# A change to a kernel

A Trainium2 kernel in raw Bass. Each change is traced through the code before it is run; then its result is given, and at the end why.

## The inputs

From the reference program:

~~~python
D_MODEL = 1024
BATCH = 1
SEQ = 2048
DEPTH = 1
MIX_WIDTH = D_MODEL
GLA_HEADS = 4
GLA_DV = (MIX_WIDTH // 2) // GLA_HEADS
GLA_DK = GLA_DV // 2
GLA_GATE_RANK = 16
GLA_GATE_NORM = 16.0
GLA_CHUNK = 16
RET_HEADS = 4
RET_DK = (MIX_WIDTH // 2) // RET_HEADS
RET_DV = RET_DK
RET_CHUNK = 128
ROPE_BASE = 10000.0
N_EXPERTS = 32
TOP_K = 4
D_EXPERT = D_MODEL
SWIGLU_LIMIT = 7.0
SWIGLU_ALPHA = 1.702
EPS = 1e-6
GLA_QK = GLA_HEADS * GLA_DK
GLA_VW = GLA_HEADS * GLA_DV
RET_QK = RET_HEADS * RET_DK
RET_VW = RET_HEADS * RET_DV
MIX_IN = 2 * GLA_QK + 2 * GLA_VW + GLA_GATE_RANK + 2 * RET_QK + 2 * RET_VW
kernel_name = 'hymba_gla_retnet_moe_adaln'
_drawn_inputs = setup_inputs
def setup_inputs(seed: int = 0) -> dict:
    key = jax.random.key(seed)
    ks = jax.random.split(key, 24)
    f32 = jnp.float32
    L, D, E, F = DEPTH, D_MODEL, N_EXPERTS, D_EXPERT
    nrm = lambda k, shape, fan: jax.random.normal(k, shape, f32) * (fan ** -0.5)
    x = jax.random.normal(ks[0], (BATCH, SEQ, D), f32)
    c = jax.random.normal(ks[1], (BATCH, D), f32)
    positions = (jnp.arange(SEQ, dtype=jnp.int32)[None, :]
                 + jax.random.randint(ks[2], (BATCH, 1), 0, 1024, dtype=jnp.int32))
    return {
        'x': x,
        'c': c,
        'positions': positions,
        'w_ada': nrm(ks[3], (L, D, 6 * D), D),
        'b_ada': 0.02 * jax.random.normal(ks[4], (L, 6 * D), f32),
        'norm1': 1.0 + 0.05 * jax.random.normal(ks[5], (L, D), f32),
        'w_in': nrm(ks[6], (L, D, MIX_IN), D),
        'w_gk2': nrm(ks[7], (L, GLA_GATE_RANK, GLA_QK), GLA_GATE_RANK),
        'b_gk': 0.1 * jax.random.normal(ks[8], (L, GLA_QK), f32),
        'gla_onorm': 1.0 + 0.05 * jax.random.normal(ks[9], (L, GLA_DV), f32),
        'ret_onorm': 1.0 + 0.05 * jax.random.normal(ks[10], (L, RET_DV), f32),
        'w_out': nrm(ks[11], (L, MIX_WIDTH, D), MIX_WIDTH),
        'norm2': 1.0 + 0.05 * jax.random.normal(ks[12], (L, D), f32),
        'w_router': nrm(ks[13], (L, D, E), D),
        'b_router': 0.01 * jax.random.normal(ks[14], (L, E), f32),
        'w_gu': nrm(ks[15], (L, E, D, 2 * F), D),
        'b_gu': 0.02 * jax.random.normal(ks[16], (L, E, 2 * F), f32),
        'w_down': nrm(ks[17], (L, E, F, D), F),
        'b_down': 0.02 * jax.random.normal(ks[18], (L, E, D), f32),
        'norm_f': 1.0 + 0.05 * jax.random.normal(ks[19], (D,), f32),
    }
def setup_inputs(seed=0):
    import zlib
    import numpy as np
    out = dict(_drawn_inputs(seed))
    spreads = {}
    factors = {'b_router': 2.673, 'b_gu': 6.905, 'b_down': 8.0}
    for name, (base, spread) in spreads.items():
        noise = np.random.default_rng([zlib.crc32(name.encode()), seed]).standard_normal(out[name].shape)
        drawn = base * np.exp(spread * noise) if base else spread * noise
        out[name] = __import__('jax').numpy.asarray(drawn.astype(out[name].dtype))
    for name, factor in factors.items():
        out[name] = (out[name] * factor).astype(out[name].dtype)
    return out
~~~

## The kernel

This version passes the check below. Parts that the changes do not touch are left out, as marked.

~~~python
from contextlib import ExitStack
import numpy as np
import concourse.bass as bass
from concourse import mybir
P = 128
F32 = mybir.dt.float32
F32R = mybir.dt.float32r
I32 = mybir.dt.int32
ALU = mybir.AluOpType
ACT = mybir.ActivationFunctionType
AX_X = mybir.AxisListType.X
D = 1024
S = 2048
NT = S // P
KD = D // P
N = 512
# ... lines 17 to 33 left out
PIECES = 4
SK = KD // PIECES
# ... lines 36 to 61 left out
    def __call__(self, ins, wait=True):
# ... lines 63 to 68 left out
def split_product(nc, out, act_hi, act_lo, w_hi, w_lo, first, last):
    nc.tensor.matmul(out, act_hi, w_hi, start=first, stop=False)
    nc.tensor.matmul(out, act_hi, w_lo, start=False, stop=False)
    return nc.tensor.matmul(out, act_lo, w_hi, start=False, stop=last)
# ... lines 73 to 89 left out
def pieces_of(raw):
    return raw[:].rearrange("p a s n -> p (a s) n").rearrange("p (r s) n -> p r s n", s=SK)
def expert_piece(A, expert, n):
    c, rows = n // PIECES, slice(n % PIECES * SK, (n % PIECES + 1) * SK)
# ... lines 94 to 129 left out
def phase_modulation(nc, k, A, keep):
# ... lines 131 to 144 left out
    acc = k.ps("acc", [P, 2, N])
# ... lines 146 to 162 left out
    with nc.Block() as block:
# ... lines 164 to 210 left out
        def _(dve):
# ... lines 212 to 222 left out
            def evacuate(n):
# ... lines 224 to 228 left out
                nc.vector.tensor_tensor(out[:, cols], acc[:, n % 2], b[:, n * N:(n + 1) * N], ALU.add).then_inc(acc_read, 1)
# ... lines 230 to 255 left out
        def _(pe):
# ... lines 257 to 260 left out
            for n in range(FIRST):
# ... lines 262 to 266 left out
                for s in range(KD):
                    if s % HK == 0:
                        pe.wait_ge(w_in[n][s // HK], 16)
                    mm = nc.tensor.matmul(acc[:, n % 2], silu_rep[:, s], w[:, n, s], start=(s == 0), stop=(s == KD - 1))
                mm.then_inc(acc_full, 1)
def phase_projection(nc, k, A, keep):
# ... lines 273 to 276 left out
    whi, wlo = (k.sb(n, [P, 2, KD, N], F32R) for n in ("w_hi", "w_lo"))
# ... lines 278 to 289 left out
    MODS, PIECES = 4, 2
# ... lines 291 to 299 left out
    acc = k.ps("acc", [P, 2, N])
    racc = k.ps("racc", [P, N])
    sq_done, dve_step, h_ready, t_done, hi_done, lo_done = k.sems(
        "sq_done dve_step h_ready t_done hi_done lo_done")
# ... lines 304 to 310 left out
    with nc.Block() as block:
# ... lines 312 to 359 left out
        def _(act):
# ... lines 361 to 363 left out
            def split_hi(g):
# ... lines 365 to 367 left out
                for q in range(QUARTERS):
                    rows = slice(q * QROWS, (q + 1) * QROWS)
                    nc.scalar.copy(whi[:, g % 2, rows], raw[:, g % 2, rows]).then_inc(whi_done, 1)
# ... lines 371 to 378 left out
            def h_hi(half, i):
# ... lines 380 to 382 left out
                for b in range(2):
                    nc.scalar.copy(hhi[:, 4 * b:4 * b + 4, i], tp[:, i % 2, 4 * b:4 * b + 4]).then_inc(hi_done, 1)
            def evacuate(half, c, i):
                act.wait_ge(mm_done, (half * NC_IN + c) * HT + i + 2)
                act.wait_ge(out_done[i % 2], ((half * NC_IN + c) * (HT // 2) + i // 2 + 1) * 16)
                if c in (C_Q, C_K):
                    scale = keep["xi_zeta"][:, 0:RH] if c == C_Q else keep["xi_zeta"][:, RH:2 * RH]
                    for h in range(RH):
                        cols = slice(h * RDK, (h + 1) * RDK)
                        ins = nc.scalar.activation(stage[:, i % 2, cols], acc[:, i % 2, cols], ACT.Identity,
                                                   scale=scale[:, h:h + 1])
                    ins.then_inc(acc_read, 1)
                else:
                    nc.scalar.activation(stage[:, i % 2], acc[:, i % 2],
# ... lines 397 to 443 left out
        def _(dve):
            step = Steps(dve, dve_step)
            post = Steps(dve, post_step, HT * (2 * 6 + 2))
            def split_lo(g, quarters=range(QUARTERS)):
                if g >= 2:
                    dve.wait_ge(mm_done, (g - 1) * HT + 1)
                for q in quarters:
                    rows = slice(q * QROWS, (q + 1) * QROWS)
                    dve.wait_ge(whi_done, g * QUARTERS + q + 1)
                    nc.vector.tensor_tensor(wlo[:, g % 2, rows], raw[:, g % 2, rows], whi[:, g % 2, rows],
                                            ALU.subtract).then_inc(wlo_done, 1)
            def make_h(half, i):
# ... lines 456 to 458 left out
                last = nc.vector.scalar_tensor_tensor(out=x[:, s], in0=x[:, s], scalar=rinv[:, s:s + 1],
# ... lines 460 to 462 left out
            def h_lo(half, i):
                for b in range(2):
                    dve.wait_ge(hi_done, (half * HT + i) * 2 + b + 1)
                    nc.vector.tensor_tensor(hlo[:, 4 * b:4 * b + 4, i], tp[:, i % 2, 4 * b:4 * b + 4],
                                            hhi[:, 4 * b:4 * b + 4, i], ALU.subtract).then_inc(lo_done, 1)
# ... lines 468 to 539 left out
        def _(pe):
            pe.sem_inc(mm_done, 1)
            pe.sem_inc(lo_done, 4)
            pe.sem_inc(acc_read, 2)
            pe.sem_inc(r_read, 1)
            def transposes(half, i):
                pe.wait_ge(h_ready, half * HT + i + 1)
                pe.wait_ge(lo_done, (half * HT + i) * 2 + 2)
# ... lines 548 to 551 left out
            for half in range(2):
                for c in range(NC_IN):
# ... lines 554 to 556 left out
                    for i in range(HT):
                        if c == 0 and 0 < i < HT - 1:
                            transposes(half, i + 1)
                        if c == 0:
                            pe.wait_ge(lo_done, (half * HT + i) * 2 + 6)
                        pe.wait_ge(acc_read, (half * NC_IN + c) * HT + i + 1)
                        for s in range(KD):
# ... lines 564 to 569 left out
                            mm = split_product(nc, acc[:, i % 2], hhi[:, s, i], hlo[:, s, i], whi[:, g % 2, s],
                                               wlo[:, g % 2, s], s == 0, s == KD - 1)
# ... lines 572 to 577 left out
                    for b in range(2 if c == 0 else 0):
# ... lines 579 to 581 left out
                        for s in range(KD):
                            for h in (hhi, hlo):
                                mm = nc.tensor.matmul(racc[:], rank[:, s], h[:, s, t0:t0 + HT // 2],
                                                      start=(s == 0 and h is hhi), stop=(s == KD - 1 and h is hlo))
# ... lines 586 to 614 left out
    R = k.sb("ret_state", [P, RH, RDK])
# ... lines 616 to 1000 left out
def routing_programs(nc, k, A, keep):
# ... lines 1002 to 1032 left out
    acc, tp, tq = k.ps("acc", [P, 2, N]), k.ps("tp", [P, KD, P]), k.ps("tq", [P, KD, P])
# ... lines 1034 to 1108 left out
    def scalar(act):
        act.sem_inc(h2_out, 16)
        load_ln_exp(nc)
        def first_weights_hi(n):
            act.wait_ge(first_in, RAW * 16)
            nc.scalar.copy(first[:, 0, n * SK:(n + 1) * SK], raw[:, n]).then_inc(first_hi, 1)
# ... lines 1115 to 1158 left out
    def vector(dve):
# ... lines 1160 to 1172 left out
        def first_weights_lo(n):
            dve.wait_ge(first_hi, n + 1)
            rows = slice(n * SK, (n + 1) * SK)
# ... lines 1176 to 1181 left out
        def residual(t, u, j, c):
# ... lines 1183 to 1185 left out
            nc.vector.tensor_tensor(x2[:, u, cols], acc[:, c], x[:, u, cols], ALU.add).then_inc(ev["x2" if c else "x2a"], 1)
# ... lines 1187 to 1308 left out
    def tensor(pe):
# ... lines 1310 to 1316 left out
        def product(t, u, c, s0=0, s1=KD):
# ... lines 1318 to 1320 left out
            for s in range(s0, s1):
                at = c * GH + s % GH
                mm = split_product(nc, acc[:, c], ohi[:, u, s], olo[:, u, s], w_hi[:, s // GH, at], w_lo[:, s // GH, at],
# ... lines 1324 to 1352 left out
            nc.tensor.matmul(sm[:, E:2 * E], const("before"), mask[:], start=True, stop=True)
# ... lines 1354 to 1369 left out
        transposed(1, 1, 0)
        product(0, 0, 0, 2, KD)
        product(0, 0, 1)
        pe.wait_ge(setup_dma, 9 * 16)
        pe.wait_ge(bd_lo, 1)
        for_tiles(pe, step)
        pe.wait_ge(table_ready, 1)
        nc.tensor.transpose(wt[0:E, 0:P], groups[:], ident)
        nc.tensor.transpose(wt[0:E, P:2 * P], tiles[:], ident).then_inc(table_t, 1)
        pe.wait_ge(table_ready, 2)
        nc.tensor.matmul(sm[:, 0:E], gT[:], const("causal")[0:E, 0:E], start=True, stop=True)
        nc.tensor.matmul(sm[:, E:2 * E], tT[:], const("before")[0:E, 0:E], start=True, stop=True).then_inc(table_t, 1)
        pe.wait_ge(table_step, 1)
        for f in range(FIELDS):
            mm = nc.tensor.matmul(wt[0:1, f * (NG + 2):(f + 1) * (NG + 2)], table[:, f:f + 1], ident[:, 0:NG + 2],
                                  start=True, stop=True)
        mm.then_inc(table_t, 1)
    return sync, gpsimd, scalar, vector, tensor
def expert_programs(nc, k, A, keep):
    const = keep["const"]
    NCH, NGU = 6, 4
    raw = pieces_of(keep["raw"])
    whi, wlo = ([keep["first"][:, part], keep["split"][:, part]] for part in range(2))
    ahi, alo = (k.sb(n, [P, GT, KD, P], F32R) for n in ("a_hi", "a_lo"))
    bias = k.sb("bias", [P, 2 * D])
    g2 = k.sb("g2", [P, D])
    xs = k.sb("rows", [P, GT, D])
    xhi, xlo = (keep["split"][:, part].rearrange("p s n -> p (s n)").rearrange("p (t s n) -> p t s n", t=GT, s=KD)
                for part in (2, 3))
    gu = k.sb("gate_up", [P, 2, N])
    act_row = k.sb("act_row", [P, GT, N])
    rec = k.sb("rec", [P, PLACES, 2], I32)
    next_token, token, share = k.sb("next_token", [P, GT], I32), k.sb("token", [P, GT], I32), k.sb("share", [P, GT])
    table = k.sb("table", [1, FIELDS * (NG + 2)], I32)
    word = k.sb("word", [1, NG + 1], I32)
    acc = k.ps("acc", [P, 5, N])
    tx = k.ps("tx", [P, 2, 4, P])
    ta = k.ps("ta", [P, 4, P])
    (word_set, rec_in, g2_in, g2_set, bias_in, hi_done, lo_done, mm_done, read_done, sg_done, act_done,
     ta_done, ahi_done, alo_done, tx_done, xhi_done, xlo_done, rows_in, y_out0, y_out1, clip_step, wait_carrier,
     sg_set, word_step, next_set, token_set, share_set, rest_in) = k.sems(
         "word_set rec_in g2_in g2_set bias_in hi_done lo_done mm_done read_done sg_done act_done "
         "ta_done ahi_done alo_done tx_done xhi_done xlo_done rows_in y_out0 y_out1 clip_step wait_carrier "
         "sg_set word_step next_set token_set share_set rest_in")
    rows_left, LEFT = keep["rows_left"], 5
    y_out = [y_out0, y_out1]
    mm_piece = [k.sem(f"mm_piece{j}") for j in range(PIECES - 1)] + [mm_done]
    raw_in = [k.sem(f"raw_in{s}") for s in range(RAW)]
    gu_b = A["b_gu"].rearrange("o e n -> (o e) n")
    MOST_GATE = SIG * LIMIT / (1.0 + np.exp(-SIG * LIMIT))
    def weighted_at(c, t):
        return gu[:, 1] if c == NGU + 1 and t == 0 else act_row[:, t]
    def bank(c, t):
        return c % 2 if t == 0 else t + 1
    def column(c):
        return (c % 2) * D + (c // 2) * N
    EXPERT, TILES, BEFORE, PLACE, COUNT, TOTAL = range(FIELDS)
    WORD = 1 << 23
    def field(eng, g, f, most):
        return eng.value_load(table[0:1, bass.ds(g * FIELDS + f, 1)], min_val=0, max_val=most)
    def load_word(eng, g):
        return eng.value_load(word[0:1, bass.ds(g, 1)], min_val=0, max_val=WORD - 1)
    def tiles_in(w):
        return w & 7
    def place_in(w):
        return (w >> 14).with_bounds(min_val=0, max_val=PLACES - GT)
    class Group:
        def __init__(self, eng, g):
            self.word = load_word(eng, g)
            self.T = tiles_in(self.word)
            self.nT = (self.word >> 3) & 7
            self.before = (self.word >> 6) & 255
            self.g = g
        def chunk_tile(self, c, t):
            return self.before * NCH + self.T * c + (t + 2)
        def chunks_before(self, c):
            return self.before * NCH + self.T * c + 1
        def pair_tile(self, q, t):
            return self.before * 2 + self.T * q + (t + 2)
        def landed(self, tiles):
# ... lines 1450 to 1455 stand in the diff
        sp.sem_inc(lo_done, RAW + PIECES)
        sp.sem_inc(read_done, 1)
        sp.wait_ge(rows_in, 16)
        sp.dma_start(g2[:], keep["mods"][:, 3]).then_inc(g2_in, 16)
        sp.wait_ge(word_set, 1)
        sp.wait_ge(rows_in, tiles_in(load_word(sp, 0)) * 16)
        sp.sem_inc(wait_carrier, 1)
        count = field(sp, 0, COUNT, NG)
        with sp.Fori(0, NG) as g:
            with sp.If(count > g):
                G = Group(sp, g)
                expert = field(sp, g, EXPERT, E - 1)
                def load(n, of):
                    sp.wait_ge(lo_done, G.pieces(n - RAW + 1))
                    sp.dma_start(raw[:, n % RAW], expert_piece(A, of, n % (PIECES * NCH))).then_inc(raw_in[n % RAW], 16)
                sp.wait_ge(act_done, G.before * 2 + 1)
                sp.dma_start(bias[:], gu_b[bass.ds(expert, 1), :].rearrange("o n -> (o n)").partition_broadcast(P)
                             ).then_inc(bias_in, 16)
                for n in range(RAW, PIECES * NCH):
                    load(n, expert)
                next_expert = field(sp, g + 1, EXPERT, E - 1)
                with sp.If(G.nT > 0):
                    for n in range(PIECES * NCH, PIECES * NCH + RAW):
                        load(n, next_expert)
                sp.nop()
    def gpsimd(pool):
        for s in (ta_done, alo_done, act_done):
            pool.sem_inc(s, 1)
        pool.sem_inc(tx_done, 1)
        def fetch_rows(g, T, place, start=0):
            if not start:
                nc.gpsimd.tensor_copy(next_token[:], rec[:, bass.ds(place, GT), 0]).then_inc(next_set, 1)
                pool.wait_ge(next_set, g + 1)
                pool.sem_inc(wait_carrier, 1)
            for t in range(start, GT):
                with pool.If(T > t):
                    pool.indirect_dma_start(out=xs[:, t], out_offset=None, in_=keep["h2"],
                                            in_offset=bass.IndirectOffsetOnAxis(ap=next_token[:, t:t + 1], axis=0)
                                            ).then_inc(rows_in, 16)
        pool.wait_ge(rec_in, 16)
        nc.gpsimd.tensor_copy(next_token[:], rec[:, 0:GT, 0]).then_inc(next_set, 1)
        pool.wait_ge(next_set, 1)
        pool.sem_inc(wait_carrier, 1)
        pool.indirect_dma_start(out=xs[:, 0], out_offset=None, in_=keep["h2"],
                                in_offset=bass.IndirectOffsetOnAxis(ap=next_token[:, 0:1], axis=0)).then_inc(rows_in, 16)
        pool.wait_ge(rows_in, 16)
        pool.wait_ge(word_set, 1)
        fetch_rows(0, tiles_in(load_word(pool, 0)), 0, start=1)
        for half in range(2):
            pool.dma_start(keep["y"][half][S:S + 1, 0:NG + 1].bitcast(I32), word[:]).then_inc(y_out[half], 16)
        pool.wait_ge(rest_in, 16)
        count, total = field(pool, 0, COUNT, NG), field(pool, 0, TOTAL, NG * GT)
        with pool.Fori(0, NG) as g:
            with pool.If(count > g):
                G = Group(pool, g)
                place, nplace = place_in(G.word), place_in(load_word(pool, g + 1))
                with pool.If(G.nT > 0):
                    pool.wait_ge(tx_done, G.before + G.T + 1)
                    pool.sem_inc(wait_carrier, 1)
                    fetch_rows(g + 1, G.nT, nplace)
                for half in range(2):
                    pool.wait_ge(y_out[half], G.landed(0))
                    pool.sem_inc(wait_carrier, 1)
                nc.gpsimd.tensor_copy(token[:], rec[:, bass.ds(place, GT), 0]).then_inc(token_set, 1)
                nc.gpsimd.tensor_copy(share[:], rec[:].bitcast(F32)[:, bass.ds(place, GT), 1]).then_inc(share_set, 1)
                pool.wait_ge(token_set, g + 1)
                pool.sem_inc(wait_carrier, 1)
                for c in (NGU, NGU + 1):
                    for t in range(GT):
                        with pool.If(G.T > t):
                            pool.wait_ge(read_done, G.chunk_tile(c, t))
                            pool.sem_inc(wait_carrier, 1)
                            pool.indirect_dma_start(
                                out=keep["y"][c - NGU],
                                out_offset=bass.IndirectOffsetOnAxis(ap=token[:, t:t + 1], axis=0),
                                in_=weighted_at(c, t), in_offset=None, compute_op=ALU.add).then_inc(y_out[c - NGU], 16)
        for half in range(2):
            pool.wait_ge(y_out[half], total * 16 + 16)
    def scalar(act):
        act.wait_ge(rows_left, LEFT)
# ... lines 1536 to 1539 left out
        for s in mm_piece:
            act.sem_inc(s, 1)
        def weights_hi(g, n, freed):
            act.wait_ge(raw_in[n % RAW], (g * (PIECES * NCH // RAW) + n // RAW + 1) * 16)
            c, j = n // PIECES, n % PIECES
            act.wait_ge(mm_piece[j], freed)
            nc.scalar.copy(whi[c % 2][:, j * SK:(j + 1) * SK], raw[:, n % RAW]).then_inc(hi_done, 1)
# ... lines 1547 to 1557 left out
        with act.Fori(0, NG) as g:
            with act.If(count > g):
# ... lines 1560 to 1564 left out
                def gate(q, t):
                    act.wait_ge(read_done, G.chunk_tile(2 * q, t))
# ... lines 1567 to 1573 left out
                for n in range(PIECES, 2 * PIECES + PIECES // 2):
                    if n % 2 == 0 and n // 2 - 1 < GT:
                        own_rows_hi(n // 2 - 1)
                    weights_hi(g, n, G.chunks_before(n // PIECES - 1))
# ... lines 1578 to 1582 left out
                for n in range(2 * PIECES + PIECES // 2, 4 * PIECES):
                    weights_hi(g, n, G.chunks_before(n // PIECES - 1))
# ... lines 1585 to 1587 left out
                for n in range(4 * PIECES, 4 * PIECES + PIECES // 2):
                    weights_hi(g, n, G.chunks_before(3))
# ... lines 1590 to 1592 left out
                for n in range(4 * PIECES + PIECES // 2, 5 * PIECES + PIECES // 2):
                    weights_hi(g, n, G.chunks_before(n // PIECES - 1))
                activations_hi(1, 0)
                next_rows_hi(0)
                for n in range(5 * PIECES + PIECES // 2, 6 * PIECES):
                    weights_hi(g, n, G.chunks_before(NGU))
# ... lines 1599 to 1601 left out
                for half in range(2):
                    with act.If(nT > 0):
                        for n in range(half * PIECES // 2, (half + 1) * PIECES // 2):
                            weights_hi(g + 1, n, G.chunks_before(NGU + 1))
                act.nop()
    def vector(dve):
# ... lines 1608 to 1621 left out
        def weights_lo(g, n):
            dve.wait_ge(hi_done, g * (PIECES * NCH) + n + 1)
            c, j = n // PIECES, n % PIECES
            rows = slice(j * SK, (j + 1) * SK)
            nc.vector.tensor_tensor(wlo[c % 2][:, rows], raw[:, n % RAW], whi[c % 2][:, rows],
                                    ALU.subtract).then_inc(lo_done, 1)
# ... lines 1628 to 1632 left out
        def gate_bias(G, g, q, t):
# ... lines 1634 to 1640 left out
            elif t < 2:
# ... lines 1642 to 1645 left out
            nc.vector.tensor_tensor(gu[:, t % 2], acc[:, bank(c, t)], bias[:, column(c):column(c) + N],
                                    ALU.add).then_inc(read_done, 1)
        def up_times_gate(G, q, t):
# ... lines 1649 to 1654 left out
            nc.vector.scalar_tensor_tensor(out=gu[:, u], in0=acc[:, bank(c, t)], scalar=1.0,
                                           in1=bias[:, column(c):column(c) + N], op0=ALU.add,
                                           op1=ALU.add).then_inc(read_done, 1)
            dve.wait_ge(read_done, G.chunk_tile(c, t))
# ... lines 1659 to 1667 left out
        with dve.Fori(0, NG) as g:
            with dve.If(count > g):
# ... lines 1670 to 1675 left out
                def weigh(c, t):
                    dve.wait_ge(mm_done, G.chunk_tile(c, t))
                    if c == NGU and t == 0:
                        dve.wait_ge(share_set, G.g + 1)
                    if c == NGU + 1 and t == 0:
                        dve.wait_ge(y_out[1], G.landed(0))
                    if c == NGU + 1 and t == 1:
                        dve.wait_ge(y_out[0], G.landed(G.T))
                    cols = slice((c - NGU) * N, (c - NGU + 1) * N)
                    nc.vector.scalar_tensor_tensor(
                        out=weighted_at(c, t), in0=acc[:, bank(c, t)],
                        scalar=share[:, t:t + 1],
                        in1=g2[:, cols], op0=ALU.mult, op1=ALU.mult).then_inc(read_done, 1)
                def next_rows_lo(t):
                    with dve.If(nT > t):
                        rows_lo(G.before + G.T, t)
                def own_rows_lo(t):
                    with dve.If(G.T > t):
                        rows_lo(G.before, t)
                for c in range(NGU):
                    for n in range(PIECES):
                        if c == 0 and n % 2 == 0:
                            own_rows_lo(n // 2 + 1)
                        weights_lo(g, PIECES * (c + 1) + n)
                    if c == 0:
                        own_rows_lo(3)
                    for t in range(GT):
                        with dve.If(G.T > t):
                            if c == 2:
                                activations_lo(0, t)
                            if c % 2 == 0:
                                gate_bias(G, g, c // 2, t)
                            else:
                                up_times_gate(G, c // 2, t)
                activations_lo(1, 0)
                for n in range(5 * PIECES, 5 * PIECES + PIECES // 2):
                    weights_lo(g, n)
                next_rows_lo(0)
                for n in range(5 * PIECES + PIECES // 2, 6 * PIECES):
                    weights_lo(g, n)
                weigh(NGU, 0)
                for t in range(1, GT):
                    with dve.If(G.T > t):
                        activations_lo(1, t)
                        weigh(NGU, t)
                with dve.If(nT > 0):
                    for n in range(PIECES):
                        weights_lo(g + 1, n)
                for t in range(GT):
                    with dve.If(G.T > t):
                        weigh(NGU + 1, t)
                dve.nop()
    def tensor(pe):
        ident = const("ident")
        def rows(t):
            for s in range(KD):
                mm = nc.tensor.transpose(tx[:, s // 4, s % 4], xs[:, t, s * P:(s + 1) * P], ident)
            mm.then_inc(tx_done, 1)
        def activations(G, q, t):
            pe.wait_ge(act_done, G.pair_tile(q, t))
            pe.wait_ge(alo_done, G.pair_tile(q, t) - 1)
            for s in range(4):
                mm = nc.tensor.transpose(ta[:, s], act_row[:, t, s * P:(s + 1) * P], ident)
            mm.then_inc(ta_done, 1)
        pe.sem_inc(xlo_done, 2)
        pe.wait_ge(rows_left, LEFT)
        pe.wait_ge(rows_in, 16)
        pe.wait_ge(xlo_done, 2)
        rows(0)
        pe.wait_ge(word_set, 1)
        count = field(pe, 0, COUNT, NG)
        with pe.Fori(0, NG) as g:
            with pe.If(count > g):
                G = Group(pe, g)
                nT = G.nT
                def next_row():
                    with pe.If(nT > 0):
                        pe.wait_ge(rows_in, (G.before + G.T + nT) * 16)
                        pe.wait_ge(xlo_done, (G.before + G.T) * 2 + 2)
                        rows(0)
                def own_rows(t):
                    with pe.If(G.T > t):
                        pe.wait_ge(rows_in, (G.before + G.T) * 16)
# ... lines 1759 to 1765 stand in the diff
                                pe.wait_ge(xlo_done, G.before * 2 + (2 * t + 4))
                            if t > 0:
                                pe.wait_ge(read_done, G.chunk_tile(c - 1, t) if c else G.chunks_before(0))
                            elif c >= 2:
# ... lines 1770 to 1779 stand in the diff
                                    activations(G, 1, 0)
                                if c == NGU and t > 0 and s == 0:
                                    activations(G, 1, t)
                                if c == NGU and t == 0:
                                    if s == 0:
                                        pe.wait_ge(alo_done, G.before * 2 + G.T + 1)
                                    if s == KD // 2:
                                        with pe.If(G.T < 2):
                                            activations(G, 1, t)
                                        next_row()
                                if c == NGU and s == KD // 2:
# ... lines 1791 to 1798 stand in the diff
    return sync, gpsimd, scalar, vector, tensor
def phase_tokens(nc, k, A, keep):
    keep["rows_left"], keep["table_step"] = k.sems("rows_left table_step")
    with ExitStack() as ctx:
        kr = Kit(nc, ctx, "rou")
        route = routing_programs(nc, kr, A, keep)
    k.signals += kr.signals
    expert = expert_programs(nc, k, A, keep)
    with nc.Block() as block:
        @block.sync
        def _(sp):
            route[0](sp)
            expert[0](sp)
        @block.gpsimd
        def _(pool):
            route[1](pool)
            expert[1](pool)
        @block.scalar
        def _(act):
            route[2](act)
            expert[2](act)
        @block.vector
        def _(dve):
            route[3](dve)
            expert[3](dve)
        @block.tensor
        def _(pe):
            route[4](pe)
            expert[4](pe)
def phase_finish(nc, k, A, keep):
    const = keep["const"]
    SLOTS = 4
    y, z = k.sb("y", [P, SLOTS, D]), k.sb("z", [P, SLOTS, D])
    squares = k.sb("squares", [P, D], mybir.dt.bfloat16)
    nf = k.sb("norm_f", [P, D])
    ssq, rms, rinv = (k.sb(n, [P, NT]) for n in ("ssq", "rms", "rinv"))
    nf_in, sq_done, rms_done, inv_done, done = k.sems("nf_in sq_done rms_done inv_done done")
    y_in = [k.sem(f"y_in{s}") for s in range(SLOTS)]
    out_done = [k.sem(f"out_done{s}") for s in range(SLOTS)]
    y_t = [a.rearrange("(t p) n -> p t n", p=P) for a in keep["y"]]
    out_t = keep["out"].rearrange("o (t p) d -> p (o t) d", p=P)
    with nc.Block() as block:
        @block.sync
        def _(sp):
            sp.dma_start(nf[:], A["norm_f"].partition_broadcast(P)).then_inc(nf_in, 16)
            for i in range(NT):
                if i >= SLOTS:
                    sp.wait_ge(done, i - SLOTS + 1)
                for half in range(2):
                    sp.dma_start(y[:, i % SLOTS, half * N:(half + 1) * N], y_t[half][:, i]).then_inc(y_in[i % SLOTS], 16)
        @block.scalar
        def _(act):
            for i in range(NT):
                act.wait_ge(y_in[i % SLOTS], 32 * (i // SLOTS + 1))
                nc.scalar.activation(squares[:], y[:, i % SLOTS], ACT.Square, accum_out=ssq[:, i:i + 1]).then_inc(sq_done, 1)
                act.wait_ge(sq_done, i + 1)
                nc.scalar.activation(rms[:, i:i + 1], ssq[:, i:i + 1], ACT.Sqrt, scale=1.0 / D,
                                     bias=const("eps")).then_inc(rms_done, 1)
        @block.vector
        def _(dve):
            dve.wait_ge(nf_in, 16)
            for i in range(NT):
                s = i % SLOTS
                dve.wait_ge(rms_done, i + 1)
                nc.vector.reciprocal(rinv[:, i:i + 1], rms[:, i:i + 1]).then_inc(inv_done, 1)
                dve.wait_ge(inv_done, i + 1)
                if i >= SLOTS:
                    dve.wait_ge(out_done[s], 16 * (i // SLOTS))
                nc.vector.scalar_tensor_tensor(out=z[:, s], in0=y[:, s], scalar=rinv[:, i:i + 1], in1=nf[:],
                                               op0=ALU.mult, op1=ALU.mult).then_inc(done, 1)
        @block.gpsimd
        def _(pool):
            for i in range(NT):
                pool.wait_ge(done, i + 1)
                pool.dma_start(out_t[:, i], z[:, i % SLOTS]).then_inc(out_done[i % SLOTS], 16)
            for s in range(SLOTS):
                pool.wait_ge(out_done[s], 16 * (NT // SLOTS))
def program(nc, A, out):
    def dram(name, shape, dt=F32):
        return nc.dram_tensor(name, shape, dt, kind="Internal").ap()
# ... lines 1879 to 1931 left out
~~~

## The check

Each version is built for the chip and then run in the instruction-level simulator with its race detector on. The run must end, and the outputs must be finite and agree with the reference within bounds. A version can fail by a data race, a semaphore race, a deadlock, NaN or inf, wrong values, a read of memory that it has not written, or a refusal by the build. The simulator fills memory that was never written with NaN and refuses most reads of bytes that still belong to an earlier tile. The race detector takes semaphore waits and drains, with what follows from them, as order. Queue order serves between TensorE's matmuls and transposes, except in the row-tile case below; on another engine it does not order a compute instruction's write after an earlier compute instruction's read, whatever the distance. It also counts as data races, when nothing orders them, two engines on one PSUM bank and 32-partition quadrant, reads included; two matmuls from different row tiles of one tiling mode into one bank and quadrant; and two Pool instructions in which different Q7 cores both read or both write the same 16 partitions, the cores being counted from each operand's start partition. A wait on an engine's compute instruction covers its earlier compute instructions. Most reads of SBUF or PSUM bytes last written under another tensor's name are refused, padding included.

## Change 1, to the kernel above

~~~diff
--- before.py
+++ after.py
@@ -1450,6 +1450,8 @@
             return (self.before + tiles) * 16 + 16
         def pieces(self, n):
             return self.g * (PIECES * NCH) + (n + RAW)
+        def highs(self, n):
+            return self.g * (PIECES * NCH) + n
     def sync(sp):
         sp.wait_ge(rows_left, LEFT)
         sp.sem_inc(hi_done, PIECES)
@@ -1759,7 +1761,7 @@
                         pe.wait_ge(xlo_done, G.before * 2 + (2 * t + 2))
                         rows(t)
                 for c in range(NCH):
-                    pe.wait_ge(lo_done, G.pieces(PIECES * c + 1))
+                    pe.wait_ge(hi_done, G.highs(PIECES * c + 1))
                     for t in range(GT):
                         with pe.If(G.T > t):
                             if c == 0:
@@ -1770,10 +1772,8 @@
                                 pe.wait_ge(read_done, G.chunk_tile(c - 2, 0))
                             a_hi, a_lo = (xhi, xlo) if c < NGU else (ahi, alo)
                             for s in range(KD):
-                                if s and s % SK == 0:
-                                    mm.then_inc(mm_piece[s // SK - 1], 1)
-                                    if t == 0:
-                                        pe.wait_ge(lo_done, G.pieces(PIECES * c + s // SK + 1))
+                                if s and s % SK == 0 and t == 0:
+                                    pe.wait_ge(hi_done, G.highs(PIECES * c + s // SK + 1))
                                 if c == 2 and s == KD - 1:
                                     activations(G, 0, t)
                                 if c == NGU - 1 and t == 1 and s == KD - 1:
@@ -1791,8 +1791,16 @@
                                     pe.wait_ge(alo_done, G.pair_tile(1, t))
                                 if c == 0 and s == 1 and t + 1 < GT:
                                     own_rows(t + 1)
-                                mm = split_product(nc, acc[:, bank(c, t)], a_hi[:, t, s], a_lo[:, t, s],
-                                                   whi[c % 2][:, s], wlo[c % 2][:, s], s == 0, s == KD - 1)
+                                for a in (a_hi, a_lo):
+                                    nc.tensor.matmul(acc[:, bank(c, t)], a[:, t, s], whi[c % 2][:, s],
+                                                     start=(s == 0 and a is a_hi), stop=False)
+                            for s in range(KD):
+                                if s % SK == 0 and t == 0:
+                                    pe.wait_ge(lo_done, G.pieces(PIECES * c + s // SK + 1))
+                                mm = nc.tensor.matmul(acc[:, bank(c, t)], a_hi[:, t, s], wlo[c % 2][:, s], start=False,
+                                                      stop=(s == KD - 1))
+                                if s % SK == SK - 1 and s < KD - 1:
+                                    mm.then_inc(mm_piece[s // SK], 1)
                             mm.then_inc(mm_done, 1)
                 pe.wait_ge(read_done, G.chunk_tile(NGU, 0))
                 pe.nop()
~~~

### Trace

1. The diff, in order.
 - `Group` gains `highs(n)` = g*24 + n, with PIECES = 4 and NCH = 6.
 - The wait at the head of each chunk `c` moves from `lo_done` to `hi_done`.
 - In the `s` loop the `mm_piece` increments go, and the `t == 0` waits at s = 2, 4, 6 now name `hi_done`.
 - The triple product becomes two passes into `acc[:, bank(c, t)]`. The first does high and low activations by `whi`, the second does high activations by `wlo`, with `lo_done` waits and `mm_piece` increments.
 - No shape or allocation changes.

2. Meaning of `hi_done`. `sp` adds 4, standing for pieces 0..3 of group 0. `weights_hi` adds 1 per piece, and DVE already waits for `g * (PIECES * NCH) + n + 1` for piece n. `highs(4c + 1)` is the value after piece 4c, and `highs(4c + j + 1)` the value after piece 4c + j. For g = 0, c = 0 the waits are 1..4; for c = 1 they are 5..8; for c = 5 they are 21..24. For g = 1, c = 0 they are 25..28, and ScalarE supplies those as `weights_hi(g + 1, n)`. The counts match.

3. Accumulation. For one tile, s = 0 with `a is a_hi` has start True, and it is the first matmul into that bank. The other 15 of the first pass and 8 of the second have start False. Total 24, as `split_product` gave 3 by 8. The last has stop True at s = 7. The PSUM page of the Trainium skill says `first_mm` clears the written bits over the bank and quadrants written, so a second start would lose a sum; there is none. `tx` fills two banks and `ta` one, so the interleaved transposes clear other banks (5 + 2 + 1 = 8). The sum is the same three terms in another order, in fp32.

4. Do the `mm_piece` counts hold? Before, each tile added 1 to pieces 0, 1, 2 at s = 2, 4, 6, and to `mm_done` at the end. Now `s % SK == SK - 1 and s < KD - 1` gives s = 1, 3, 5, so pieces 0, 1, 2, and `mm_done` again at the end. One per tile each.

5. Can `whi` or `wlo` be overwritten early? ScalarE writes `whi[c % 2]` piece j after `mm_piece[j]` reaches all tiles of chunk c - 2. The increment sits on the second-pass matmul of that piece, after the whole first pass. The TensorE page says matmuls start and complete in program order, so the readers of `whi` are covered, as are those of `wlo` piece j. DVE also reads `whi` when making `wlo`; the second pass waits for `lo_done` of piece j at s = 2j before incrementing, so ScalarE still follows that read. Later tiles need no renewed wait, since the queue follows tile 0.

6. Is each `wlo` read after its write? `lo_done` starts at RAW + 4, and `pieces(4c + j + 1)` is g*24 + 4c + j + 1 + RAW, reached when piece 4c + j is done. In group 0 the first four come from the routing part, ahead of `word_set`, for which TensorE waits. Closed.

7. Does the later `mm_piece` make a cycle? Waits within the first pass now precede the current tile's increments.
 - c = 2, s = 7: `activations(G, 0, t)` needs pair 0 from chunk 1. DVE first makes pieces 8..11, whose high parts need chunk 0 released. No dependence on chunk 2.
 - c = 3, t = 1, s = 7: `activations(G, 1, 0)` needs `mm_done` of (3, 0), already given, and DVE pieces 16..19, whose high parts ask `chunks_before(3)`, tiles of chunks 0..2. Pieces 20 and 21 ask `chunks_before(4)`, but ScalarE issues them after 19.
 - c = 4, t = 0, s = 4: high and low parts of pair 1 tile 0 follow pieces 20, 21, which need only chunk 3 complete. `next_row` needs rows fetched after this group's transposes.
 - c = 4, t = 1, s = 0: `alo_done` of (1, 0) again follows chunk 3, not this tile.
 No cycle in printed lines; part of the ScalarE order is left out.

8. Activations. In chunk 4 the first half of `ahi`/`alo` is waited for at s = 0 and the second at s = 4, both in the first pass, so the second pass reads completed tiles. `xhi` of tile 0 is rewritten for the next group only after `rows(0)` in chunk 4, behind chunk 3's matmuls. In chunk 0 `own_rows(t + 1)` still runs once, at s = 1 of the first pass.

9. Is `hi_done` safe as a semaphore for a second waiter? For group 0, chunk 0, TensorE waits for 1..4. `sp` adds 4 after `rows_left`; ScalarE adds 1 each for pieces 4..7 after its own `rows_left` wait. Old DVE waits began at 5, which ScalarE's four early pieces cannot meet alone, since piece 8 needs a load issued after the `sp` increment. Can value 1 come from ScalarE? Before `weights_hi(g, 4)` stands `own_rows_hi(1)`. When group 0 has more than one tile, it uses the transposes of `own_rows(1)`, issued after TensorE passed value 1, so only the `sp` increment meets it, and that gives all four. With one tile in group 0 that link is absent. Whether another orders ScalarE or TensorE after `sp` lies in the left-out lines 1536 to 1539 and the producer of `word_set`.

10. That open point is the one real hazard. An average of 2048 * 4 / 32 = 256 rows per expert makes two or more tiles in group 0 likelier, though routing may be skewed. The data order does not depend on it, since TensorE waits for `rows_left` itself.

11. Weighing. Counts, bank use, release order and the DVE read of `whi` close. The riskiest new access is the first-pass read of `whi` before `wlo` exists, closed by `pe.wait_ge(hi_done, G.highs(PIECES * c + s // SK + 1))`; its release is closed by the second-pass `lo_done` wait before `mm_piece`. A semaphore race at values 1..4 is possible but conditional. The forecast is a pass.

Verdict before the run: it passes the check (chance of passing: 66 in 100).

### Result

The version failed with a data race.

~~~text
PsumBankConflict: PSUM bank conflict (core 0): PE WRITE(tok_bank_acc) and the earlier DVE READ(tok_bank_acc) both use PSUM bank 1, partitions 0-31, and nothing orders them: the earlier instruction is DVE instruction #1789 and engine PE is only synchronized with DVE instructions through #1788.
Prior Instruction I-10168 : DVE TensorScalarPtr wait:S[tok_y_out1]>=R[DVE_tmp_10165] out=[dt.float32@tok_gate_up_set+512:[[1024, 128], [1, 512]]] in=[dt.float32@tok_bank_acc_set+512:[[2560, 128], [1, 512]], dt.float32@tok_share_set:[[4, 128], [1, 1]], dt.float32@tok_g2_set+512:[[1024, 128], [1, 512]]] op0=AluOpType.mult reverse0=False op1=AluOpType.mult reverse1=False apply_transpose=False is_tensor_scalar_addr=False is_scalar_tensor_tensor=True is_tensor_tensor_scan=False negate_second_output=False  update:S[tok_read_done]++1
Current Instruction I-11122 :  PE Matmult out=[dt.float32@tok_bank_acc_set+512:[[2560, 128], [1, 512]]] in=[dt.float32r@weights_split_set:[[16384, 128], [1, 512]], dt.float32r@weights_split_set+8192:[[16384, 128], [1, 128]]] start_tensor_calc=True stop_tensor_calc=False tile_size=(128, 128) tile_position=(0, 0) 
~~~

## Trying a fix

The message names the DVE read in `weigh(NGU + 1, 0)`: bank 1, `tok_g2_set+512`, wait on `tok_y_out1`. The PE write combines `whi[1]` with `xhi` at s = 0, start True: chunk 1, tile 0 of a later group. `elif c >= 2:` leaves that chunk without a `read_done` wait; the group's closing wait covers only `chunk_tile(NGU, 0)`, DVE's earlier read. Before, the head's `lo_done` wait for piece 4 implied the read, because DVE makes that piece after all of the previous group's `weigh` calls. `pe.wait_ge(hi_done, G.highs(PIECES * c + 1))` dropped this link. Chunk 0's t = 1 wait hides it unless the new group has one tile. A repair must order that chunk behind the previous group's reads; `chunks_before(0)` counts exactly these. The other `acc` writes have waits.

~~~diff
--- before.py
+++ after.py
@@ -1769,4 +1769,6 @@
                             if t > 0:
                                 pe.wait_ge(read_done, G.chunk_tile(c - 1, t) if c else G.chunks_before(0))
+                            elif c == 1:
+                                pe.wait_ge(read_done, G.chunks_before(0))
                             elif c >= 2:
                                 pe.wait_ge(read_done, G.chunk_tile(c - 2, 0))
~~~

`before * NCH + 1` is reached after the previous group's last `weigh`, which covers the bank 1 read. In group 0 it is 1, added by `sp` before the bias load that DVE's first read needs, so the semaphore stays ordered. Those `weigh` calls need no matmul of the new group, so no cycle arises. The remaining risk is another order that `lo_done` used to give, or `hi_done` values 1 to 4 in left-out lines; a pass is likelier. Chance of passing: 84 in 100.

The patched version passed the check.

The patched version passed, so the run bears out the missing bank 1 order; it was not run on a chip. This cures the fault and keeps both passes. The count asks for every earlier group's reads, though only the previous group's tile 0 of chunk 5 needs waiting for. That "DVE's first read needs" the bias load rests on left-out lines of `gate_bias`, a likely guess.

## Why change 1 failed

The rule is in the check's text and on the PSUM page of the Trainium skill: two engines on one bank and quadrant need an order. Before the change, `lo_done` at `G.pieces(5)` gave it through DVE's own program order; ScalarE's `hi_done` does not. That page records PSUM_COLLISION and wrong reads, and the start matmul can also overwrite the sum first; a chip would be exposed (not run).

The trace in hindsight. No step visited the accumulator's readers across groups. Step 1 noted that `pe.wait_ge(lo_done, G.pieces(PIECES * c + 1))` became a `hi_done` wait. Steps 2 and 6 then treated it only as a guard on weights, and step 11 closed "bank use" on step 3's count of starts and banks. That closing and the forecast of a pass in step 11 are false.

Listing the wait of each chunk's tile 0 would have shown the gap. Chunk 0 has `pe.wait_ge(read_done, G.chunk_tile(NGU, 0))` at the previous group's end and chunks 2 to 5 have the `c >= 2` branch; chunk 1 has neither.

Step 10 called the `hi_done` question "the one real hazard", which is false. The patched version keeps those `hi_done` waits and passed the check, so no race was reported there. Step 10 also used a likely tile count of two or more to play down a case; that case was group 0, and this fault opens in a one-tile group after it. In step 7, "No dependence on chunk 2" is too broad: for t = 2 or 3, `activations(G, 0, t)` waits for the low part of tile t - 1, which DVE makes after `gate_bias` of (2, t - 2). That tile's matmuls come earlier in the queue, so no cycle follows.

To carry over. When a wait is moved to a semaphore that another engine raises, list everything the old engine had finished by that count, including PSUM reads of the previous loop trip, and check each reused bank for a remaining wait, down to a trip with one tile.
